# A change to a kernel

A Trainium2 kernel in raw Bass. Each change is traced through the code before it is run; then its result is given, and at the end why.

## The inputs

From the reference program:

~~~python
D_MODEL = 1024
BATCH = 1
SEQ = 256
DEPTH = 1
N_HEADS = 8
QK_NOPE_DIM = 64
QK_ROPE_DIM = 32
V_HEAD_DIM = 64
Q_LORA_RANK = 256
KV_LORA_RANK = 256
ROPE_THETA = 10000.0
ATTN_WIDTH = N_HEADS * V_HEAD_DIM
Q_BLOCK = 128
FOURIER_GROUPS = 8
FOURIER_GROUP_DIM = 64
FOURIER_WIDTH = FOURIER_GROUPS * FOURIER_GROUP_DIM
N_BRANCHES = 2
N_EXPERT_GROUPS = 4
EXPERTS_PER_GROUP = 8
N_EXPERTS = N_EXPERT_GROUPS * EXPERTS_PER_GROUP
TOP_K_INNER = 2
D_EXPERT = 256
N_ADA = 6
EPS = 1e-6
IN_SIZES = (Q_LORA_RANK, KV_LORA_RANK, QK_ROPE_DIM, FOURIER_WIDTH, N_BRANCHES * D_MODEL)
IN_SPLITS = tuple(int(v) for v in np.cumsum(IN_SIZES)[:-1])
IN_COLS = int(sum(IN_SIZES))
DEPTH_2 = 2
GRID_W = 64
CTX_LEN = 256
HEAD_DIM = 64
NA_HEADS = D_MODEL // 2 // HEAD_DIM
NA_WIN_ROWS = 8
NA_WIN_COLS = 16
DIFF_HEAD_DIM = 64
DIFF_V_DIM = 2 * DIFF_HEAD_DIM
DIFF_HEADS = D_MODEL // 2 // DIFF_V_DIM
NA_WIDTH = NA_HEADS * HEAD_DIM
DIFF_QK_WIDTH = DIFF_HEADS * 2 * DIFF_HEAD_DIM
N_MOD = 9
def setup_inputs(seed=0):
    out = dict(first_inputs(seed))
    for name, value in second_inputs(seed + 1).items():
        if name != "x":
            out[name + "_2"] = value
    return out
def setup_inputs(seed=0):
    import zlib
    import numpy as np
    out = dict(_drawn_inputs(seed))
    spreads = {}
    factors = {'g_norm_mix': 8.0,
     'g_q_lat': 8.0,
     'g_kv_lat': 8.0,
     'b_gates': 8.0,
     'g_norm_ffn': 2.821,
     'b_router_group': 6.133,
     'b_router_expert': 8.0,
     'na_rpb_2': 6.134}
    for name, (base, spread) in spreads.items():
        noise = np.random.default_rng([zlib.crc32(name.encode()), seed]).standard_normal(out[name].shape)
        drawn = base * np.exp(spread * noise) if base else spread * noise
        out[name] = __import__('jax').numpy.asarray(drawn.astype(out[name].dtype))
    for name, factor in factors.items():
        out[name] = (out[name] * factor).astype(out[name].dtype)
    return out
~~~

## The kernel

This version passes the check below. Parts that the changes do not touch are left out, as marked.

~~~python
import concourse.bass as bass
from concourse import mybir
from contextlib import ExitStack
import numpy as np
P = 128
D = 1024
KD = D // P
S = 256
TB = S // P
EPS = 1e-6
H1, NOPE, ROPE, VD = 8, 64, 32, 64
QKD = NOPE + ROPE
# ... lines 13 to 19 left out
NA_H, DF_H, HD = 8, 4, 64
NKT = 2 * TB
# ... lines 22 to 52 left out
MOD_AT, _n = {}, 0
for _name, _c in (("first", 8), ("gates", 13), ("moe", 25), ("ctx_ff", FF_UNITS), ("ff00", FF_UNITS),
                  ("mixer", 5), ("ff01", FF_UNITS), ("ff10", FF_UNITS), ("cin", 6), ("ff11", 3)):
    MOD_AT[_name] = _n
# ... lines 57 to 74 left out
def build(nc, pages, mpages, acts, vecs, mbias, small):
# ... lines 76 to 78 left out
    with ctx:
# ... lines 80 to 82 left out
        def sem(name):
            if name not in sems:
                sems[name] = ctx.enter_context(nc.semaphore(name))
            return sems[name]
# ... lines 87 to 101 left out
        XR = sb("XR", [P, KD, S])
# ... lines 103 to 131 left out
        ST = sb("ST", [P, 32])
# ... lines 133 to 154 left out
        V1 = reg(8448, TB, H1 * VD)
# ... lines 156 to 158 left out
        PT1 = XR[:, 4:8, :].rearrange("p (a b) t -> p a b t", a=2)
# ... lines 160 to 202 left out
        QA = reg(0, 4, S)
        KA = reg(1024, 4, 2 * S)
        VA = reg(3072, NKT, 512)
        P2 = reg(5120, 2, 2, 512)
        PROBA = reg(5120, 4, 512)
        PROBD = [P2[:, 0], P2[:, 1], CTf[:, 0:1024].rearrange("p (m t) -> p m t", m=2)]
        PT2 = reg(7168, 2, NKT, S)
# ... lines 210 to 250 left out
        s_modp = sem("mod_product")
        s_tile = sem("tile_done")
        s_fa = sem("act_read_tile")
        s_fd = sem("dve_read_tile")
        s_modev = sem("mod_taken")
# ... lines 256 to 271 left out
        tiles, order = {}, []
        freed = {"act": 0, "dve": 0}
        done = [0]
        def tile(name, n, banks, reader, page=None, own=None, free=None):
            for i in range(n):
                ends = page(i) if callable(page) else None if page is None else page + i
                if own is not None:
                    ready = own
                elif ends is None:
                    done[0] += 1
                    ready = (s_tile, done[0])
                else:
                    ready = (s_page, ends + 1)
                if free is not None:
                    rel = free(i)
                else:
                    freed[reader] += 1
                    rel = ({"act": s_fa, "dve": s_fd}[reader], freed[reader])
                b = banks[i % len(banks)]
                tiles[name, i] = (b, ready, rel)
                order.append((name, i))
# ... lines 293 to 315 left out
        turned(3)
        for q in range(2):
            tile(f"g{q}", 1, ((5, 2)[q],), "act", G_AT[q])
        for h in range(H1 + 3):
            if h == 2:
# ... lines 321 to 331 stand in the diff
            tile(f"g{q}", 1, ((1, 0)[(q - 3) % 2],), "act", G_AT[q])
        for half in range(2):
            for kind in range(2):
                for q in (2 * half, 2 * half + 1):
                    tile(f"br{'af'[kind]}{q}", 1, ((2, 3), (4, 5))[kind][q % 2:q % 2 + 1], "dve",
# ... lines 337 to 347 left out
        sums("acc_00", PA["ff00"] + FF_UNITS * UNIT_PAGES - 1)
        tile("kac0", 1, (4,), "act")
        tile("ss6", 1, (MISC,), "act")
        tile("kac1", 1, (5,), "act")
        tile("kax", 2, (0, 1), "act", page=PA["proj_a"])
# ... lines 353 to 369 stand in the diff
            tile(f"kb{'xc'[c]}{i}", 1, (((2, 3), (0, 1))[i][c],), ("dve", "act")[c], page=PA["proj_b"] + 2 + i if c else None)
        for q in range(2):
            tile(f"qb{q}", 1, (q,), "dve", PA["proj_b"] + q)
        turned2(0), key2(0, 0), turned2(1), key2(0, 1), key2(1, 0), turned2(2), key2(1, 1), turned2(3)
        tile("vb0", 2, (0, 1), "dve", page=lambda j: PA["proj_b"] + 4)
# ... lines 375 to 387 left out
        tile("sssub", 2, (0, 1), None, own=None, free=lambda i: (sem("sub_norm"), i + 1))
# ... lines 389 to 402 left out
        prev_free, last = {}, {}
        for key in order:
            b, _, rel = tiles[key]
            prev_free[key] = last.get(b)
            last[b] = rel
        def bank(name, i=0):
            return PS[tiles[name, i][0]]
        def opened(pe, name, i=0):
            if prev_free[name, i] is not None:
                pe.wait_ge(*prev_free[name, i])
            return bank(name, i)
        def filled(eng, name, i=0):
            eng.wait_ge(*tiles[name, i][1])
            return bank(name, i)
# ... lines 417 to 557 left out
            def link(ins):
                chain[0] += 1
                ins.then_inc(sem("pool_chain"), 1)
                pool.wait_ge(sem("pool_chain"), chain[0])
# ... lines 562 to 618 left out
        def _(pe):
# ... lines 620 to 633 left out
            def mod_product(m, i=0, nv=1):
                pe.wait_ge(s_macc, i * 2 + (m + 1))
                if m:
                    pe.wait_ge(s_modev, i * 2 + m)
# ... lines 638 to 643 left out
            def norm_chunk(n, c):
# ... lines 645 to 648 left out
                if c == NCH - 1:
                    last.then_inc(s_tile, 1)
# ... lines 651 to 660 left out
            def tile_page(ps, x, w, high, low):
                for k in range(KD):
# ... lines 663 to 668 left out
                    for h in range(2):
                        last = mm(ps[:, h * S:(h + 1) * S], w(0, k, h), x[1][:, k, :], start=False, stop=(k == KD - 1),
                                  skip_group_check=True)
# ... lines 672 to 685 left out
            def ff_pass(name, norm_of, between=()):
# ... lines 687 to 694 left out
                def unit(u, i, vectors):
# ... lines 696 to 709 left out
                    if vectors:
                        for at_unit, ss in MID_NORM[name]:
                            if u >= at_unit:
                                pe.wait_ge(*tiles[ss, 0][2])
# ... lines 714 to 721 left out
                    for j in range(2):
                        pe.wait_ge(s_hid, i * 4 + (2 * U + j + 3))
                        for b in range(KD):
                            last = down(b, j)
                            if u == n - 1 and j == 1 and b % 2 and b < KD - 1:
                                last.then_inc(s_tile, 1)
# ... lines 728 to 748 left out
            def row_turn(j):
                pe.wait_ge(sem("row_copied") if j < 3 else sem("last_row_copied"), j + 1 if j < 3 else 1)
                for b in range(2):
                    c = S + 2 * BY_PE[j] + b
                    last = mm(PS[MODB][:, c:c + 1], ROWS[j][:, b * P:(b + 1) * P], ONES[0:1, 0:1], start=True, stop=True,
                              skip_group_check=True)
                return last
            def column_sum(j):
                pe.wait_ge(sem("first_summed"), j + 1)
                for b in range(2):
                    c = S + 2 * BY_DVE[j] + b
                    mm(PS[MODB][:, c:c + 1], MACC[:, j // 2, j % 2, b * P:(b + 1) * P], ONES[:, 0:1], start=True, stop=True,
                       skip_group_check=True)
# ... lines 762 to 784 left out
            last.then_inc(s_tile, 1)
# ... lines 786 to 790 left out
            last.then_inc(s_tile, 1)
# ... lines 792 to 796 left out
            mm(ps[NOPE:QKD, 0:S], ROTA[NOPE:QKD, NOPE:QKD], KS[NOPE:QKD, :], start=True, stop=True).then_inc(s_tile, 1)
            def gate(q):
                linear(G_AT[q], opened(pe, f"g{q}"), Y)
            def up_query(t):
# ... lines 801 to 806 left out
                last.then_inc(s_tile if t < 3 else s_page, 1)
            def up_key(t):
# ... lines 809 to 814 left out
                last.then_inc(s_tile if t < 1 else s_page, 1)
            def turn_query(t):
                ps = opened(pe, f"rot{t}")
                pe.wait_ge(sem("q_sin"), t + 1)
                mm(ps[NOPE:QKD, :], ROTA[NOPE:QKD, NOPE:QKD], QS[NOPE:QKD, 2 * t:2 * t + 2, :].rearrange("p a t -> p (a t)"),
                   start=True, stop=True).then_inc(s_tile, 1)
# ... lines 821 to 831 left out
            w = shaped([a[:, 0:KL * H1 * VD] for a in arrived(UP_AT["uv"])], "p (k n) -> p k n", k=KL)
            for t in range(TB):
# ... lines 834 to 837 left out
                last.then_inc(s_tile if t < TB - 1 else s_page, 1)
# ... lines 839 to 843 left out
            def scores1(h):
# ... lines 845 to 847 left out
                for qb in range(TB):
                    last = mm(ps[:, qb * S:(qb + 1) * S], QK[:, h, qb * P:(qb + 1) * P], KH[:, h, :],
                              start=True, stop=True)
                last.then_inc(s_tile, 1)
            def turn1(h):
                ps = opened(pe, f"pt{h}")
                pe.wait_ge(sem("pn1"), h + 1)
                for kb in range(TB):
                    for qb in range(TB):
# ... lines 857 to 872 stand in the diff
                    for t in range(4):
                        tb, fp = t // 2, t % 2
                        ps = opened(pe, "fd", t)
                        for q in range(2):
                            last = mm(ps[:, q * S:(q + 1) * S], FT[:, 2 * fp + q, tb * P:(tb + 1) * P],
                                      DFTD[:].rearrange("p c n -> p (c n)"), start=True, stop=True)
# ... lines 879 to 890 stand in the diff
            for t in range(2):
                ps = opened(pe, "fs", t)
                for q in range(2):
                    ft = 2 * t + q
                    for c in range(4):
                        last = mm(ps[:, q * S:(q + 1) * S], U2[:, c // 2, c % 2, ft * P:(ft + 1) * P],
                                  DFTS[:, c // 2, c % 2, :], start=(c == 0), stop=(c == 3))
                last.then_inc(s_tile, 1)
# ... lines 899 to 901 left out
            for half in range(2):
                for kind, x in ((0, [a[:, 0:4, :] for a in YC]), (1, [a[:, 4:8, :] for a in YC])):
                    if half == 0:
                        pe.wait_ge(*((sem("at_done"), 4), (sem("fo_done"), 2))[kind])
                    for q in (2 * half, 2 * half + 1):
                        ps = opened(pe, f"br{'af'[kind]}{q}")
                        last = linear(BR_AT + 2 * half + kind, ps, x, k_tiles=4, wcol=512, off=(q % 2) * S, inc=(q % 2 == 1))
                        if q % 2 == 0:
                            last.then_inc(s_tile, 1)
# ... lines 911 to 926 left out
            def logits():
                ps = opened(pe, "rt")
                for k in range(KD):
                    pe.wait_ge(s_yf, KD + k + 1)
                    last = mm(ps[0:NG + NEXP, 0:S], WRT[:, k, :], XS[:, k, :], start=(k == 0), stop=(k == KD - 1),
                              skip_group_check=True)
                last.then_inc(s_tile, 1)
            def turn_logits():
# ... lines 935 to 938 left out
                last.then_inc(s_tile, 1)
# ... lines 940 to 944 left out
            def ranks():
# ... lines 946 to 948 left out
                mm(ps[:, 0:2 * NG], TRI, OH.rearrange("p t g -> p (t g)"), start=True, stop=False, skip_group_check=True)
                mm(ps[:, NG:2 * NG], ONES[:], OH[:, 0, :], start=False, stop=True, skip_group_check=True)
                mm(ps[:, 2 * NG:3 * NG], ONES[:], OH[:, 0, :], start=True, stop=False, skip_group_check=True)
                mm(ps[:, 2 * NG:3 * NG], ONES[:], OH[:, 1, :], start=False, stop=True, skip_group_check=True)\
                    .then_inc(sem("ranked"), 1)
            def gather(j, r):
# ... lines 955 to 963 left out
                for k in range(4):
                    for t in range(TB):
                        last = mm(ps[:, k * P:(k + 1) * P], YT[:, t, (4 * r + k) * P:(4 * r + k + 1) * P], EM[j % 2][:, t, :],
                                  start=(t == 0), stop=(t == TB - 1), skip_group_check=True)
                last.then_inc(s_gat, 1)
            def aux(j):
# ... lines 970 to 978 left out
                for t in range(TB):
                    last = mm(ps[:, S:S + NE8], EM[j % 2][:, t, :], CW8[:, t, :], start=(t == 0), stop=(t == TB - 1),
                              skip_group_check=True)
                last.then_inc(s_aux, 1)
            def to_tokens(ps, slots, r):
                for b in range(2):
                    k = 2 * r + b
                    for j in slots:
                        for part in OS[j]:
                            last = mm(ps[:, b * S:(b + 1) * S], part[:, k * P:(k + 1) * P], ET[:, j % 3, :],
                                      start=(j == slots[0] and part is OS[j][0]), stop=(j == slots[-1] and part is OS[j][1]),
                                      skip_group_check=True)
# ... lines 991 to 999 left out
            def last_scatter():
                for r in range(4):
                    if r % 2 == 0:
                        pe.wait_ge(s_osl, 2 * (GSLOTS - 1) + r // 2 + 1)
                    to_tokens(opened(pe, "acc_moe", r), (GSLOTS - 1,), r).then_inc(s_tile, 1)
            def gate_up(t, half):
# ... lines 1006 to 1023 left out
                for k in range(KD):
# ... lines 1025 to 1027 left out
                    for part in range(2):
                        last = mm(out[:, part, :], x[0][:, k, :], low_of(u, part, k), start=False, stop=(k == KD - 1),
                                  skip_group_check=True)
# ... lines 1031 to 1047 left out
            def turn_hid(t):
# ... lines 1049 to 1052 left out
                if t in MOD_JOBS and t <= 15:
                    pe.wait_ge(s_modev, MOD_AT["moe"] + MOD_JOBS.index(t))
# ... lines 1055 to 1057 left out
            def down(t):
# ... lines 1059 to 1066 left out
                if u in SPLIT_DOWN:
# ... lines 1068 to 1070 left out
                    for j in range(2):
                        for n in range(2):
                            o, cols = PS[out_banks(slot_j)[n]][:, :], slice(n * 512, (n + 1) * 512)
                            mm(o, HTH[:, j, :], wh[j][:, cols], start=False, stop=False, skip_group_check=True)
                            mm(o, HTL[:, j, :], wh[j][:, cols], start=False, stop=False, skip_group_check=True)
                            last = mm(o, HTH[:, j, :], wl[j][:, cols], start=False, stop=(u % NE8 == NE8 - 1 and j == 1),
                                      skip_group_check=True)
# ... lines 1078 to 1080 left out
                for j in range(2):
                    for n in range(2):
                        last = mm(PS[out_banks(slot_j)[n]][:, :], HTT[:, j, :], w[:, j * D + n * 512:j * D + n * 512 + 512],
                                  start=(u % NE8 == 0 and j == 0), stop=(u % NE8 == NE8 - 1 and j == 1), skip_group_check=True)
# ... lines 1085 to 1127 left out
            def mid_norm(name, u, n):
                pe.wait_ge(s_modev, MOD_AT[name] + u - 1)
# ... lines 1130 to 1132 left out
            mod_product(MOD_AT["mixer"] - 1)
            linear(PA["proj_a"], opened(pe, "kac0"), YC, inc=False, ready=lambda k: y_ready(5, k)).then_inc(s_tile, 1)
            norm(6)
            linear(PA["proj_a"] + 1, opened(pe, "kac1"), YC, inc=False).then_inc(s_tile, 1)
# ... lines 1137 to 1148 left out
            mod_product(MOD_AT["mixer"])
            for q in range(2):
                linear(QA_AT[q], opened(pe, "qa", q), Y)
            mod_product(MOD_AT["mixer"] + 1)
            value(VA_AT[1], opened(pe, "va1x"), Y, s_tile)
            def turn2(name, semn, a, src):
                ps = opened(pe, name)
                pe.wait_ge(sem(semn), a + 1)
                for kt in range(NKT):
                    last = nc.tensor.transpose(ps[:, kt * P:(kt + 1) * P], src[:, kt * P:(kt + 1) * P], IDENT[:])
# ... lines 1159 to 1191 stand in the diff
                for q in range(2):
                    last = mm(ps[:, q * S:(q + 1) * S], ROTB[:], BS[:, t, q, :], start=True, stop=True)
                last.then_inc(s_tile, 1)
            def key2(i, c):
                last = linear(PA["proj_b"] + 2 + i, opened(pe, f"kb{'xc'[c]}{i}"), (Y, YC)[c], inc=(c == 1))
                if c == 0:
                    last.then_inc(s_tile, 1)
            pe.wait_ge(sem("in_mid"), 16 * N_MID)
            for q in range(2):
                linear(PA["proj_b"] + q, opened(pe, f"qb{q}"), Y)
# ... lines 1202 to 1209 left out
            mod_product(MOD_AT["mixer"] + 2)
            value(PA["proj_b"] + 4, opened(pe, "vb0", 0), Y, None)
            value(PA["proj_b"] + 4, opened(pe, "vb0", 1), YC, s_page)
            value(PA["proj_b"] + 5, opened(pe, "vb1x"), Y, s_tile)
            mod_product(MOD_AT["mixer"] + 3)
            def subnorm_sum(t):
                ps = opened(pe, "sssub", t)
                pe.wait_ge(sem("sub_sq"), t + 1)
                for c in range(4):
                    last = mm(ps[:, c:c + 1], XR[:, 2 * t + c // TB, c % TB * P:(c % TB + 1) * P], ONES[:, 0:1],
                              start=True, stop=True, skip_group_check=True)
                last.then_inc(s_tile, 1)
            for a in range(DF_N + 3):
                if a < DF_N:
                    h, qb = a // TB, a % TB
                    if a == 0:
                        pe.wait_ge(sem("rope2"), 1)
                        pe.wait_ge(s_fa, tiles["kbc1", 0][2][1])
                    for mp in range(2):
                        o = HD * mp
                        ps = opened(pe, f"sd{2 * a + mp}")
                        mm(ps[:, :], QA[o:o + HD, h, qb * P:(qb + 1) * P], KA[o:o + HD, h, :],
                           start=True, stop=True).then_inc(s_tile, 1)
                if a == 1:
                    value(PA["proj_b"] + 5, opened(pe, "vb1c"), YC, s_page)
                if 2 <= a < DF_N + 2:
                    turn2(f"ptd{a - 2}", "pn3", a - 2, PROBD[(a - 2) % 3][:, 0, :])
                if a >= 3:
                    b = a - 3
                    h, qb = b // TB, b % TB
                    if qb == 1:
                        if h == 0:
                            pe.wait_ge(s_fd, tiles["vb1c", 0][2][1])
                        ps = opened(pe, f"od{h}")
                        pe.wait_ge(sem("pt3"), b + 1)
                        for kt in range(NKT):
                            last = mm(ps[:, 0:S], VA[:, kt, h * P:(h + 1) * P], PT2[:, h % 2, kt, :],
                                      start=(kt == 0), stop=(kt == NKT - 1))
                        last.then_inc(s_tile, 1)
                if a == DF_N + 2:
                    subnorm_sum(0)
            def subnorm_spread(t):
                pe.wait_ge(sem("sub_diagonal"), t + 1)
                mm(bank("sssub", t)[:, :], ONES[:], RT[:], start=True, stop=True, skip_group_check=True)\
                    .then_inc(sem("sub_spread"), 1)
            def out_half(q, half):
                w = shaped(arrived(PA["aout"] + q), "p (k n) -> p k n", k=KD)
                ps = opened(pe, "aout", q) if half == 0 else bank("aout", q)
# ... lines 1258 to 1309 left out
        def _(act):
            f = nc.scalar.activation
            chain = [0]
            def link(ins):
                chain[0] += 1
                ins.then_inc(s_ac, 1)
                act.wait_ge(s_ac, chain[0])
# ... lines 1317 to 1322 left out
            def norm_squares(n, source=None, page=None):
# ... lines 1324 to 1327 left out
                for c in range(NCH):
                    if source is not None:
                        act.wait_ge(s_fd, tiles[source, c][2][1])
# ... lines 1331 to 1349 left out
            def split(p, i=0):
# ... lines 1351 to 1353 left out
                f(WH[:, p % SLOTS, :], raw[:, p % SLOTS, :], ACT.Copy).then_inc(s_hi, 1)
# ... lines 1355 to 1378 left out
            def soft_exp(out, ps, bias, total):
                return f(out, ps, ACT.Exp, bias=bias, accum_out=total)
# ... lines 1381 to 1389 left out
            def row_copy(j):
                act.wait_ge(sem("row_summed"), j + 1)
                f(ROWS[j], PS[1 + j][0:1, 0:FU], ACT.Copy).then_inc(sem("row_copied"), 1)
# ... lines 1393 to 1403 left out
            ps = filled(act, "q")
            f(XR[:, 0:KL, :], ps[:, :].rearrange("p (a t) -> p a t", a=2), ACT.Square).then_inc(sem("lat_sq"), 1)
            after(PA["win_q"])
            ps = filled(act, "kv")
            f(XR[:, KL:2 * KL, :], ps[:, :].rearrange("p (a t) -> p a t", a=2), ACT.Square).then_inc(sem("lat_sq"), 1)
            ps = filled(act, "sslat")
# ... lines 1410 to 1415 left out
            def gates(qs):
                for q in qs:
                    ps = filled(act, f"g{q}")
# ... lines 1419 to 1425 left out
            def exp1(h):
                act.wait_ge(sem("mx1"), h + 1)
                ps = bank(f"s{h}")
                for qb in range(TB):
                    c = 4 * (h % 2) + qb
                    last = soft_exp(PROB1[h % 3][:, qb, :], ps[:, qb * S:(qb + 1) * S], ST[:, c:c + 1], ST[:, c + 2:c + 3])
                last.then_inc(sem("exp1"), 1)
            def copy1(h):
# ... lines 1434 to 1443 stand in the diff
            for q in range(4):
                after(BR_AT + q)
            norm(1, "wout", PA["wout"])
            after(PA["wout"] + 3)
            def state_norm():
                norm_result(3)
                norm_squares(4)
            def expert_split(u, part):
# ... lines 1452 to 1454 left out
                f(PAIRH[u % 2][:, part, :], expert_raw(u, part), ACT.Copy).then_inc(s_mhi, 1)
            def gathered_hi(j, r):
                act.wait_ge(s_gat, 2 * j + r + 1)
                ps = PS[gather_bank(j, r)]
                f(XGH[j][:, 4 * r:4 * r + 4, :], ps[:, :].rearrange("p (k n) -> p k n", k=4), ACT.Copy).then_inc(s_xh, 1)
            def hid_copy(t):
# ... lines 1461 to 1463 left out
                f(HTH if t in SPLIT_JOBS else HTT, PS[TURN][:, 0:2 * P].rearrange("p (j n) -> p j n", j=2), ACT.Copy)\
                    .then_inc(s_ght, 1)
            def down_split(u):
# ... lines 1467 to 1469 left out
                for j in range(2):
                    last = f(down_high(u)[j], down_page(u)[:, j * D:(j + 1) * D], ACT.Copy)
                last.then_inc(sem("expert_down_high"), 1)
            def out_copy(j):
# ... lines 1474 to 1476 left out
                for n in range(2):
                    f(OS[j][0][:, n * 512:(n + 1) * 512], PS[out_banks(j)[n]][:, :], ACT.Copy).then_inc(s_os, 1)
            for a in range(4):
                act.wait_ge(sem("tokens_turned"), a + 1)
                f(YT[:, a // 2, (a % 2) * 512:(a % 2) * 512 + 512], PS[1 + a][:, :], ACT.Copy).then_inc(sem("tokens_copied"), 1)
# ... lines 1482 to 1484 left out
            def split_halves(part):
                act.wait_ge(*expert_in(0, part))
                for half in range(2):
                    cols = slice(half * PAGE // 2, (half + 1) * PAGE // 2)
                    f(PAIRH[0][:, part, cols], expert_raw(0, part)[:, cols], ACT.Copy)\
# ... lines 1490 to 1549 left out
            def queries(base):
                for q in range(2):
                    free(f(QA[:, 2 * q:2 * q + 2, :], two(filled(act, "qa", q)), ACT.Copy, scale=HD ** -0.5), "qa", q)
                    after(base + q)
            def key_half(nm, i, q, c):
                free(f(KA[:, 2 * q:2 * q + 2, c * S:(c + 1) * S], two(filled(act, nm, i)), ACT.Copy), nm, i)
            key_half("kac0", 0, 0, 1)
            norm_result(6)
            key_half("kac1", 0, 1, 1)
            for q in range(2):
                key_half("kax", q, q, 0)
                after(PA["proj_a"] + q)
            after(VA_AT[0])
# ... lines 1563 to 1580 stand in the diff
            for q in range(2):
                key_half(f"kbc{q}", 0, q, 1)
                after(PA["proj_b"] + 2 + q)
            def sub_squares(t):
                act.wait_ge(s_fd, tiles[f"od{2 * t + 1}", 0][2][1])
                if t == 0:
                    act.wait_ge(sem("na_split"), 1)
                f(XR[:, 2 * t:2 * t + 2, :], MG[:, 2 * t:2 * t + 2, :], ACT.Square).then_inc(sem("sub_sq"), 1)
            def sub_root(t):
                f(ST[:, 16 + 4 * t:20 + 4 * t], filled(act, "sssub", t)[:, 0:4], ACT.Sqrt, bias=EPSC[:, 0:1], scale=1.0 / P)\
                    .then_inc(sem("sub_root"), 1)
            after(PA["proj_b"] + 4)
            for a in range(DF_N + 2):
                if a < DF_N:
                    for mp in range(2):
                        act.wait_ge(sem("mx3"), 2 * a + mp + 1)
                        c = 4 * (a % 2) + mp
                        soft_exp(PROBD[a % 3][:, mp, :], bank(f"sd{2 * a + mp}")[:, :], ST[:, c:c + 1], ST[:, c + 2:c + 3])\
                            .then_inc(sem("exp3"), 1)
                if a >= 2:
                    b = a - 2
                    ps = filled(act, f"ptd{b}")
                    h, qb = b // TB, b % TB
                    f(PT2[:, h % 2, :, qb * P:(qb + 1) * P], ps[:, :].rearrange("p (a t) -> p a t", a=NKT), ACT.Copy)\
# ... lines 1605 to 1619 left out
            for q in range(4):
                free(f(CG[:, 2 * q:2 * q + 2, :], two(filled(act, f"cg{q}")), ACT.Copy), f"cg{q}")
# ... lines 1622 to 1634 left out
        def _(dve):
            v = nc.vector
            chain = [0]
            def link(ins):
                chain[0] += 1
                ins.then_inc(s_dc, 1)
                dve.wait_ge(s_dc, chain[0])
            def free(ins, name, i=0):
                assert tiles[name, i][2][0] == s_fd
                ins.then_inc(s_fd, 1)
# ... lines 1645 to 1667 left out
            def mod_take(m, i=0, nv=1):
# ... lines 1669 to 1671 left out
                v.tensor_tensor(cols(MODT), mod_bank(m, i)[:, S:S + 4].rearrange("p (b v) -> p b v", v=2)[:, :, 0:nv], cols(MB),
                                ALU.add).then_inc(s_modev, 1)
# ... lines 1674 to 1676 left out
            def norm_coef(n):
                dve.wait_ge(*tiles[f"ss{n}", 0][2])
                v.reciprocal(RT[:, 0:S], RT[:, 0:S]).then_inc(s_ri, 1)
# ... lines 1680 to 1779 left out
            v.memset(ST[:, 26:27], 0.0).then_inc(s_macc, len(FIRST))
# ... lines 1781 to 1784 left out
            v.tensor_tensor(MODT[:, 0:16, 0], PS[MODB][:, S:S + 16], MB[:, 0:16, 0], ALU.add).then_inc(s_modev, len(FIRST))
            dve.wait_ge(s_modev, MOD_AT["gates"])
# ... lines 1787 to 1793 left out
            dve.wait_ge(*tiles["kr", 0][2])
            v.memset(ST[:, 28:29], 0.0).then_inc(sem("kr_sin"), 1)
            dve.wait_ge(*tiles["sslat", 0][2])
# ... lines 1797 to 1825 left out
            def turned(t):
                ps, k = filled(dve, f"rot{t}"), slice(2 * t, 2 * t + 2)
                dve.wait_ge(*tiles[f"qh{t}", 0][2])
# ... lines 1829 to 1845 left out
            dve.wait_ge(*tiles["rotk", 0][2])
# ... lines 1847 to 1849 left out
            dve.wait_ge(*tiles["rot3", 0][2])
            v.memset(ST[:, 31:32], 0.0).then_inc(sem("rope1"), 1)
            mod_step(10, (0,))
            mod_step(11, (0,))
            def max1(h):
                ps = filled(dve, f"s{h}")
                c = 4 * (h % 2)
                v.tensor_reduce(ST[:, c:c + 2], two(ps), AX.X, ALU.max, negate=True).then_inc(sem("mx1"), 1)
# ... lines 1858 to 1864 left out
            for h in range(H1 + 4):
# ... lines 1866 to 1881 left out
                if h >= 4:
                    if (h - 4) % 2 == 1:
                        pr = (h - 4) // 2
                        free(split(filled(dve, f"o{pr}")[:, 0:S], OPERANDS["yc"], pr), f"o{pr}")
            dve.wait_ge(s_fd, tiles["o3", 0][2][1])
            v.memset(ST[:, 31:32], 0.0).then_inc(sem("at_done"), 4)
# ... lines 1888 to 1890 left out
            dve.wait_ge(*tiles["fs", 1][2])
            v.memset(ST[:, 30:31], 0.0).then_inc(sem("fo_done"), 2)
# ... lines 1893 to 1898 left out
            dve.wait_ge(s_fa, tiles["g7", 0][2][1])
            dve.wait_ge(s_modev, 12)
# ... lines 1901 to 1917 left out
            dve.wait_ge(s_modev, MOD_AT["moe"] - 1)
# ... lines 1919 to 1936 left out
            dve.wait_ge(*tiles["rtt", 0][2])
# ... lines 1938 to 2066 left out
            for t in range(NJOB):
# ... lines 2068 to 2095 left out
                if j > 1 and 1 <= e <= 4:
                    if e == 1 and j == 2:
                        dve.wait_ge(s_modev, (ADA + 48) // 2)
# ... lines 2099 to 2122 left out
            mod_take(MOD_AT["mixer"] - 1)
            norm(6)
            dve.wait_ge(sem("in_mid"), 16 * N_MID)
            for h in range(NA_H):
                last = v.tensor_tensor(bias_of(h), bias_of(h), MASK[:].unsqueeze(1).broadcast_to([P, 6, GRID]), ALU.add)
            link(last)
            def take_value(name, i, q, c):
                free(v.tensor_copy(VA[:, 2 * c:2 * c + 2, q * S:(q + 1) * S], two(filled(dve, name, i))), name, i)
            mod_sum(MOD_AT["mixer"], (1,))
            take_value("va0", 0, 0, 0)
            take_value("va0", 1, 0, 1)
# ... lines 2134 to 2162 stand in the diff
                ps, scale = filled(dve, name), HD ** -0.5 if t < 2 else 1.0
                x = QA[:, 2 * t:2 * t + 2, :] if t < 2 else KA[:, 2 * (t - 2):2 * (t - 2) + 2, 0:S]
                v.scalar_tensor_tensor(out=BS[:, t, :, :], in0=two(ps), scalar=scale, in1=CSB[:, 1:2, :].broadcast_to([P, 2, S]),
                                       op0=ALU.mult, op1=ALU.mult).then_inc(sem("b_sin"), 1)
                free(v.scalar_tensor_tensor(out=x, in0=two(ps), scalar=scale, in1=CSB[:, 0:1, :].broadcast_to([P, 2, S]),
                                            op0=ALU.mult, op1=ALU.mult), name)
                dve.wait_ge(*tiles[name, 0][2])
            def turned2(t):
                ps = filled(dve, f"rotb{t}")
                x = QA[:, 2 * t:2 * t + 2, :] if t < 2 else KA[:, 2 * (t - 2):2 * (t - 2) + 2, 0:S]
# ... lines 2173 to 2178 left out
            mod_sum(MOD_AT["mixer"] + 2, (1,))
# ... lines 2180 to 2182 left out
            dve.wait_ge(*tiles["rotb3", 0][2])
            v.memset(ST[:, 31:32], 0.0).then_inc(sem("rope2"), 1)
            mod_step(MOD_AT["mixer"] + 3)
            take_value("vb0", 0, 0, 0)
            take_value("vb0", 1, 0, 1)
            mod_take(MOD_AT["mixer"] + 3)
            take_value("vb1x", 0, 1, 0)
            def maxd(a):
                for mp in range(2):
                    ps = filled(dve, f"sd{2 * a + mp}")
                    c = 4 * (a % 2) + mp
                    v.tensor_reduce(ST[:, c:c + 1], ps[:, :], AX.X, ALU.max, negate=True).then_inc(sem("mx3"), 1)
            def normd(a):
                c = 4 * (a % 2)
                dve.wait_ge(sem("exp3"), 2 * a + 2)
                link(v.reciprocal(ST[:, c + 2:c + 4], ST[:, c + 2:c + 4]))
                prob = PROBD[a % 3]
                link(v.tensor_scalar(prob[:, 1, :], prob[:, 1, :], ST[:, c + 3:c + 4], LAMT[:, 4:5], ALU.mult, ALU.mult))
                v.scalar_tensor_tensor(out=prob[:, 0, :], in0=prob[:, 0, :], scalar=ST[:, c + 2:c + 3],
                                       in1=prob[:, 1, :], op0=ALU.mult, op1=ALU.subtract)\
                    .then_inc(sem("pn3"), 1)
            for a in range(DF_N + 4):
# ... lines 2205 to 2208 left out
                if a == 1:
                    split(XR[:, 0:4, :], OPERANDS["y"], slice(0, 4)).then_inc(sem("na_split"), 1)
                    take_value("vb1c", 0, 1, 1)
                if a >= 4 and (a - 4) % 2 == 1:
                    h = (a - 4) // 2
                    free(v.tensor_copy(MG[:, h, :], filled(dve, f"od{h}")[:, 0:S]), f"od{h}")
            for t in range(2):
                k, root = slice(2 * t, 2 * t + 2), ST[:, 16 + 4 * t:20 + 4 * t]
                dve.wait_ge(sem("sub_root"), t + 1)
                link(v.reciprocal(root, root))
# ... lines 2219 to 2224 left out
                link(v.scalar_tensor_tensor(out=MG[:, k, :], in0=MG[:, k, :], scalar=LAMT[:, 5:6], in1=two(bank("sssub", t)),
                                            op0=ALU.mult, op1=ALU.mult))
                split(MG[:, k, :], OPERANDS["y"], slice(4 + 2 * t, 6 + 2 * t)).then_inc(sem("sub_norm"), 1)
            dve.wait_ge(*tiles["od3", 0][2])
            residual("aout", (HT, modcol(MOD0 + 40)))
            norm(7)
            mod_sum(MOD_AT["mixer"] + 4, (1,))
# ... lines 2232 to 2250 left out
            for q in range(4):
                ps = filled(dve, f"ch{q}")
                dve.wait_ge(*tiles[f"cg{q}", 0][2])
                free(v.tensor_tensor(UU[:, 2 * q:2 * q + 2, 1:S + 1], two(ps), CG[:, 2 * q:2 * q + 2, :], ALU.mult), f"ch{q}")
                dve.wait_ge(*tiles[f"ch{q}", 0][2])
# ... lines 2256 to 2389 left out
~~~

## The check

Each version is built for the chip and then run in the instruction-level simulator with its race detector on. The run must end, and the outputs must be finite and agree with the reference within bounds. A version can fail by a data race, a semaphore race, a deadlock, NaN or inf, wrong values, a read of memory that it has not written, or a refusal by the build. The simulator fills memory that was never written with NaN and refuses most reads of bytes that still belong to an earlier tile.

## Change 1, to the kernel above

~~~diff
--- before.py
+++ after.py
@@ -321,11 +321,11 @@
                 tile("fd", 4, (3, 4, 5, 2), "dve")
             if h < H1:
                 tile(f"s{h}", 1, ((0, 1)[h % 2],), None, free=lambda i, h=h: (sem("exp1"), h + 1))
+            if h >= 4 and h % 2 == 0:
+                tile(f"o{(h - 4) // 2}", 1, ((3, 7)[((h - 4) // 2) % 2],), "dve",
+                     own=(sem("o1_done"), (h - 4) // 2 + 1))
             if 2 <= h < H1 + 2:
                 tile(f"pt{h - 2}", 1, ((2, 5)[h % 2],), None, free=lambda i, h=h: (sem("pt1"), h - 1))
-            if h >= 3 and (h - 3) % 2 == 0:
-                tile(f"o{(h - 3) // 2}", 1, ((3, 7)[((h - 3) // 2) % 2],), "dve",
-                     own=(sem("o1_done"), (h - 3) // 2 + 1))
         tile("g2", 1, (0,), "act", G_AT[2])
         tile("fs", 2, (2, 3), "dve")
         for q in range(3, 8):
@@ -353,17 +353,22 @@
         tile("va0", 2, (2, 3), "dve", page=lambda j: VA_AT[0])
         tile("qa", 2, (0, 1), "act", page=lambda q: QA_AT[q])
         tile("va1x", 1, (4,), "dve")
-        NA_N = NA_H * TB
+        NA_PAIRS = NA_H // 2
+        NA_N = NA_PAIRS * TB
         for a in range(NA_N + 3):
             if a < NA_N:
-                tile(f"sa{a}", 1, ((0, 1, 7)[a % 3],), None, free=lambda i, a=a: (sem("exp2"), a + 1))
+                for side in range(2):
+                    tile(f"sa{2 * a + side}", 1, (((0, 1), (7, 6))[a % 2][side],), None,
+                         free=lambda i, a=a, side=side: (sem("exp2"), 2 * a + side + 1))
             if a == 1:
                 tile("va1c", 1, (5,), "dve", VA_AT[1])
+            if a >= 4 and a % 2 == 0:
+                tile(f"oa{(a - 4) // 2}", 1, ((4, 5)[((a - 4) // 2) % 2],), "dve",
+                     own=(sem("oa_done"), (a - 4) // 2 + 1))
             if 2 <= a < NA_N + 2:
-                tile(f"pta{a - 2}", 1, ((2, 3)[a % 2],), None, free=lambda i, a=a: (sem("pt2"), a - 1))
-            if a >= 3 and (a - 3) % 4 == 1:
-                tile(f"oa{(a - 3) // 4}", 1, ((4, 5)[((a - 3) // 4) % 2],), "dve",
-                     own=(sem("oa_done"), (a - 3) // 4 + 1))
+                for side in range(2):
+                    tile(f"pta{2 * (a - 2) + side}", 1, ((2, 3)[side],), None,
+                         free=lambda i, a=a, side=side: (sem("pt2"), 2 * (a - 2) + side + 1))
         def turned2(t):
             tile(f"rotb{t}", 1, ((4, 5)[t % 2],), "dve")
         def key2(i, c):
@@ -857,16 +862,15 @@
                         last = nc.tensor.transpose(ps[:, kb * S + qb * P:kb * S + (qb + 1) * P],
                                                    PROB1[h % 3][:, qb, kb * P:(kb + 1) * P], IDENT[:])
                 last.then_inc(s_tile, 1)
-            def pv1(h):
-                if h % 2 == 0:
-                    opened(pe, f"o{h // 2}")
-                ps = bank(f"o{h // 2}")
-                pe.wait_ge(sem("pt1"), h + 1)
-                o = VD * (h % 2)
+            def pv1(pair):
+                ps = opened(pe, f"o{pair}")
+                pe.wait_ge(sem("pt1"), 2 * pair + 2)
                 for kb in range(TB):
-                    last = mm(ps[o:o + VD, 0:S], V1[:, kb, h * VD:(h + 1) * VD], PT1[:, h % 2, kb, :],
-                              start=(kb == 0), stop=(kb == TB - 1), skip_group_check=True)
-                return last
+                    for side in range(2):
+                        h = 2 * pair + side
+                        last = mm(ps[VD * side:VD * (side + 1), 0:S], V1[:, kb, h * VD:(h + 1) * VD], PT1[:, side, kb, :],
+                                  start=(kb == 0), stop=(kb == TB - 1), skip_group_check=True)
+                last.then_inc(sem("o1_done"), 1)
             for h in range(H1 + 3):
                 if h == 2:
                     pe.wait_ge(s_fd, tiles["f", 1][2][1])
@@ -879,12 +883,10 @@
                         last.then_inc(s_tile, 1)
                 if h < H1:
                     scores1(h)
+                if h >= 4 and h % 2 == 0:
+                    pv1((h - 4) // 2)
                 if 2 <= h < H1 + 2:
                     turn1(h - 2)
-                if h >= 3:
-                    last = pv1(h - 3)
-                    if (h - 3) % 2 == 1:
-                        last.then_inc(sem("o1_done"), 1)
             gate(2)
             mod_product(12)
             pe.wait_ge(s_fd, tiles["fd", 3][2][1])
@@ -1159,33 +1161,32 @@
                 last.then_inc(s_tile, 1)
             for a in range(NA_N + 3):
                 if a < NA_N:
-                    h, qb = a // TB, a % TB
-                    o = HD * (h % 2)
+                    pair, qb = a // TB, a % TB
                     if a == 0:
                         pe.wait_ge(s_fa, tiles["qa", 1][2][1])
-                    ps = opened(pe, f"sa{a}")
-                    mm(ps[:, :], QA[o:o + HD, h // 2, qb * P:(qb + 1) * P], KA[o:o + HD, h // 2, :],
-                       start=True, stop=True).then_inc(s_tile, 1)
+                    ps = [opened(pe, f"sa{2 * a + side}") for side in range(2)]
+                    for side in range(2):
+                        rows = slice(HD * side, HD * (side + 1))
+                        mm(ps[side][:, :], QA[rows, pair, qb * P:(qb + 1) * P], KA[rows, pair, :],
+                           start=True, stop=True).then_inc(s_tile, 1)
                 if a == 1:
                     value(VA_AT[1], opened(pe, "va1c"), YC, s_page)
+                if a >= 4 and a % 2 == 0:
+                    pair = (a - 4) // 2
+                    if pair == 0:
+                        pe.wait_ge(s_fd, tiles["va1c", 0][2][1])
+                    ps = opened(pe, f"oa{pair}")
+                    pe.wait_ge(sem("pt2"), 4 * pair + 4)
+                    for kt in range(NKT):
+                        for side in range(2):
+                            h = 2 * pair + side
+                            last = mm(ps[HD * side:HD * (side + 1), 0:S], VA[:, kt, h * HD:(h + 1) * HD], PT2[:, side, kt, :],
+                                      start=(kt == 0), stop=(kt == NKT - 1), skip_group_check=True)
+                    last.then_inc(sem("oa_done"), 1)
                 if 2 <= a < NA_N + 2:
-                    turn2(f"pta{a - 2}", "pn2", a - 2, PROBA[:, (a - 2) % 4, :])
-                if a >= 3:
-                    b = a - 3
-                    h, qb = b // TB, b % TB
-                    if qb == 1:
-                        if h == 0:
-                            pe.wait_ge(s_fd, tiles["va1c", 0][2][1])
-                        if h % 2 == 0:
-                            opened(pe, f"oa{h // 2}")
-                        ps = bank(f"oa{h // 2}")
-                        pe.wait_ge(sem("pt2"), b + 1)
-                        o = HD * (h % 2)
-                        for kt in range(NKT):
-                            last = mm(ps[o:o + HD, 0:S], VA[:, kt, h * HD:(h + 1) * HD], PT2[:, h % 2, kt, :],
-                                      start=(kt == 0), stop=(kt == NKT - 1), skip_group_check=True)
-                        if h % 2 == 1:
-                            last.then_inc(sem("oa_done"), 1)
+                    for side in range(2):
+                        b = 2 * (a - 2) + side
+                        turn2(f"pta{b}", "pn2", b, PROBA[:, b % 4, :])
             def turned2(t):
                 ps = opened(pe, f"rotb{t}")
                 pe.wait_ge(sem("b_sin"), t + 1)
@@ -1434,10 +1435,10 @@
                 ps = filled(act, f"pt{h}")
                 f(PT1[:, h % 2, :, :], ps[:, :].rearrange("p (a t) -> p a t", a=2), ACT.Copy).then_inc(sem("pt1"), 1)
             for h in range(H1 + 2):
+                if h >= 2:
+                    copy1(h - 2)
                 if h < H1:
                     exp1(h)
-                if h >= 2:
-                    copy1(h - 2)
             act.wait_ge(sem("lam_dot"), 1)
             f(LAMT[:, 2:4], LAMT[:, 0:2], ACT.Exp).then_inc(sem("lam_exp"), 1)
             gates(range(2, 8))
@@ -1563,18 +1564,18 @@
             queries(QA_AT[0])
             f(ST[:, 24:25], EPSC[:, 0:1], ACT.Exp)
             for a in range(NA_N + 2):
-                if a < NA_N:
-                    act.wait_ge(sem("mx2"), a + 1)
-                    c = 4 * (a % 2)
-                    soft_exp(PROBA[:, a % 4, :], bank(f"sa{a}")[:, :], ST[:, c:c + 1], ST[:, c + 2:c + 3])\
-                        .then_inc(sem("exp2"), 1)
-                if a >= 2:
-                    b = a - 2
-                    ps = filled(act, f"pta{b}")
-                    h, qb = b // TB, b % TB
-                    f(PT2[:, h % 2, :, qb * P:(qb + 1) * P], ps[:, :].rearrange("p (a t) -> p a t", a=NKT), ACT.Copy)\
-                        .then_inc(sem("pt2"), 1)
-                if a == 3:
+                for side in range(2):
+                    if a >= 2:
+                        qb = a % TB
+                        ps = filled(act, f"pta{2 * (a - 2) + side}")
+                        f(PT2[:, side, :, qb * P:(qb + 1) * P], ps[:, :].rearrange("p (a t) -> p a t", a=NKT), ACT.Copy)\
+                            .then_inc(sem("pt2"), 1)
+                    if a < NA_N:
+                        b, c = 2 * a + side, 4 * (a % 2) + side
+                        act.wait_ge(sem("mx2"), b + 1)
+                        soft_exp(PROBA[:, b % 4, :], bank(f"sa{b}")[:, :], ST[:, c:c + 1], ST[:, c + 2:c + 3])\
+                            .then_inc(sem("exp2"), 1)
+                if a == 2:
                     after(VA_AT[1])
             for q in range(2):
                 after(PA["proj_b"] + q)
@@ -2134,29 +2135,31 @@
             mod_step(MOD_AT["mixer"] + 1)
             mod_take(MOD_AT["mixer"] + 1)
             take_value("va1x", 0, 1, 0)
-            def maxa(a):
-                h, qb = a // TB, a % TB
-                ps = filled(dve, f"sa{a}")
-                c = 4 * (a % 2)
+            def maxa(a, side):
+                h, qb = 2 * (a // TB) + side, a % TB
+                ps = filled(dve, f"sa{2 * a + side}")
+                c = 4 * (a % 2) + side
                 link(v.tensor_tensor(ps[:, 0:S].rearrange("p (r c) -> p r c", c=GRID),
                                      ps[:, 0:S].rearrange("p (r c) -> p r c", c=GRID),
                                      bias_of(h)[:, 2 - 2 * qb:6 - 2 * qb, :], ALU.add))
                 v.tensor_reduce(ST[:, c:c + 1], ps[:, :], AX.X, ALU.max, negate=True).then_inc(sem("mx2"), 1)
             def norma(a):
                 c = 4 * (a % 2)
-                dve.wait_ge(sem("exp2"), a + 1)
-                link(v.reciprocal(ST[:, c + 2:c + 3], ST[:, c + 2:c + 3]))
-                v.tensor_scalar(PROBA[:, a % 4, :], PROBA[:, a % 4, :], ST[:, c + 2:c + 3], None, ALU.mult)\
-                    .then_inc(sem("pn2"), 1)
+                dve.wait_ge(sem("exp2"), 2 * a + 2)
+                link(v.reciprocal(ST[:, c + 2:c + 4], ST[:, c + 2:c + 4]))
+                for side in range(2):
+                    prob = PROBA[:, (2 * a + side) % 4, :]
+                    v.tensor_scalar(prob, prob, ST[:, c + 2 + side:c + 3 + side], None, ALU.mult).then_inc(sem("pn2"), 1)
             for a in range(NA_N + 4):
                 if a < NA_N:
-                    maxa(a)
+                    maxa(a, 0)
+                    maxa(a, 1)
                 if 1 <= a <= NA_N:
                     norma(a - 1)
                 if a == 1:
                     take_value("va1c", 0, 1, 1)
-                if a >= 4 and (a - 4) % 4 == 3:
-                    pr = (a - 4) // 4
+                if a >= 5 and a % 2 == 1:
+                    pr = (a - 5) // 2
                     free(v.tensor_copy(XR[:, pr, :], filled(dve, f"oa{pr}")[:, 0:S]), f"oa{pr}")
             def sines2(t):
                 name = f"qb{t}" if t < 2 else f"kbx{t - 2}"
~~~

### Trace

1. The hunks, in order.
   - Tile table, part one: `o{pair}` is declared at even h from 4, before `pt`; banks 3 and 7, `o1_done`.
   - Tile table, neighbourhood part: `NA_PAIRS` = 4 and `NA_N` = 8; two `sa` per trip on banks (0,1) or (7,6); `oa` at even a from 4 on banks 4/5; two `pta` on banks 2/3.
   - PE `pv1(pair)`: two heads interleaved, issued before `turn1`.
   - PE neighbourhood loop: two scores, one paired value product and two turns.
   - ACT: `copy1` before `exp1`; the same swap in the second loop; `after(VA_AT[1])` at a = 2.
   - DVE: `maxa(a, side)`, a paired reciprocal in `norma`, and `oa` taken at odd a from 5.

2. Does the `pv1` schedule match its tiles? Trips h = 4, 6, 8, 10 call pairs 0..3, and the table declares o0..o3 at the same trips. `range(H1 + 3)` ends at 10, so pair 3 is issued. `o1_done` rises once per pair to 4. DVE takes o0 at h = 5 and o3 at h = 11, inside `range(H1 + 4)`. The order of DVE releases is still o0..o3, then `fs`. The counts agree.

3. Can `copy1(2)` overwrite `PT1[:, 0]` while `pv1(0)` reads it? At h = 4 PE issues `pv1(0)`, then `turn1(2)`, whose last transpose raises `s_tile`. `copy1(2)` waits for that value. The Trainium skill (TensorE page) states that matmuls start and complete in program order, so `pv1(0)` has finished. At h = 5, `copy1(3)` follows `turn1(3)`, later still. Closed.

4. Do the interleaved accumulation groups clear each other? Side 0 writes partitions 0..63 and side 1 writes 64..127 of one bank. The Trainium skill's PSUM page puts zero regions at bank × quadrant and calls groups in different quadrants independent. Each side's `start` clears only its own two quadrants. The final matmul carries the increment and completes last.

5. Does `copy1` before `exp1` close a cycle? At h = 4, `copy1(2)` needs `turn1(2)`. That follows `scores1(4)`, which needs `exp1` ≥ 3, reached at ACT trip 2. It also follows `pv1(0)`, which needs `pt1` ≥ 2, reached at ACT trip 3. `pn1` ≥ 3 needs `exp1(2)`, also past. For h = 2, `turn1(0)` on bank 2 needs `fd` 3 released by DVE; the DVE lines that release it are left out. The printed lines show no cycle.

6. Neighbourhood ordering. `PROBA` has four slots, and exp b overwrites slot b % 4, last read by turn b-4. For a = 2, side 0, b = 4: ACT first waits for `pta0`, which is turn 0's increment, and then writes. Side 1 pairs `pta1` with b = 5. For a = 7, b = 14 and 15 follow `pta10` and `pta11`. The slots hold.
   `PT2[:, side]`: pair 0 is read at a = 4 before turns 4 and 5 are issued, so their copies come after the reads. `pt2` ≥ 4·pair + 4 gives 4, 8, 12, 16, and 16 copies exist. `oa_done` reaches 4, and DVE takes at a = 5, 7, 9, 11 within `range(12)`. These close too.

7. Statistics and counts. `ST` columns: for a even, maxima are 0,1 and sums 2,3; for a odd, 4,5 and 6,7. `norma(a-2)` precedes `maxa(a)` on DVE, and `exp2` for trip a waits for `mx2` of trip a, so sums are not overwritten early. `exp2` ≥ 2a + 2 covers both sides. The reciprocal is linked before its columns serve as scalars. `s_tile` order is sa, sa, pta, pta in both table and PE. `bias_of(h)` takes h = 2·(a // 2) + side, 0..7.

8. Is bank 6 free when `sa3` is written? The old scores used 0, 1 and 7. Now a = 1 gives `sa2` on 7 and `sa3` on 6. `MODB` is defined in left-out lines, so it must be located from users. `mod_take` adds from `mod_bank(m, i)[:, S:S + 4]`, a PSUM bank that is not a tile and therefore has no entry in `prev_free`. Before the loop PE runs `mod_product(MOD_AT["mixer"] + 1)`, then `value(... "va1x" ...)`; DVE runs `mod_take(MOD_AT["mixer"] + 1)`, then `take_value("va1x", ...)`.

9. Which bank can that be? In the passing code old `sa0`, `sa1`, `sa2` wrote 0, 1 and 7 with no preceding PE wait on this `mod_take`. Bank 4 takes `va1x` right after the product, and bank 5 takes `va1c` at a = 1. All five would overwrite the product before an ordered take. Banks 2 and 3 hold `va0`, with its own DVE readers, around the same products. Bank 6 appears in no printed tile near here. Elimination leaves the modulation product in bank 6, columns 256..259.

10. What orders PE's `sa3` after that take? Follow the waits. `va1x` waits for bank 4's earlier user, whose printed predecessor `kac0` is released by ACT. Trip 0 waits `s_fa` for `qa` 1, and `sa0` and `sa1` reuse the `qa` banks, also ACT releases. `sa2` and `sa3` wait for earlier tile users of 7 and 6, which can only be tiles declared before this take. No wait names `s_modev`. The next `s_modev` wait is `mod_product(MOD_AT["mixer"] + 2)`, after the loop. The first DVE result after the take that PE needs is `s_fd` for `va1c` or `pn2`, met after trip 1. Page work by DVE for `va1x` would precede the take, since `take_value` follows it directly.

11. Consequence. `sa3` has `start=True` over all 512 columns, so it writes columns 256..259 while `mod_take` may not have read them. It is a TensorE write against a VectorE read of the same bytes and bank. The Trainium skill's PSUM page makes that pairing a bank collision even without shared bytes.
    At the far end, `sa15` on bank 6 is consumed before `mod_product(... + 2)`: turn 15 waits `pn2` ≥ 16, which follows all exps. Only the entry to the loop is open.

12. Legality of the rest. `sa` pairs use rows 0..63 and 64..127 on different banks, so row tiles do not share a bank. Operands start at partitions 0 and 64. No new buffer is allocated.

13. Weighing. The rewritten pairing, slots and counters hold. The open place is the bank added to the scores: an unordered PE write against DVE's read of the modulation product. Its weak point is that `MODB` is inferred by elimination. The forecast is a data race reported at `sa3`, ahead of any wrong value.

Verdict before the run: it fails with a data race (chance of passing: 17 in 100).

### Result

The version failed with a data race.

~~~text
PsumBankConflict: PSUM bank conflict (core 0): PE WRITE(bank6) and the earlier DVE READ(bank6) both use PSUM bank 6, partitions 0-31, and nothing orders them: the earlier instruction is DVE instruction #1334 and engine PE is only synchronized with DVE instructions through #1333.
Prior Instruction I-17542 : DVE TensorTensor wait:S[mod_product]>=70 out=[dt.float32@MODT_set+276:[[416, 128], [2, 2]]] in=[dt.float32@bank6_set+256:[[512, 128], [2, 2]], dt.float32@MB_set+276:[[416, 128], [2, 2]]] op=AluOpType.add  update:S[mod_taken]++1
Current Instruction I-8483 :  PE Matmult out=[dt.float32@bank6_set:[[512, 128], [1, 512]]] in=[dt.float32@R_set+705536:[[11008, 64], [1, 512]], dt.float32@R_set+704640:[[11008, 64], [1, 128]]] start_tensor_calc=True stop_tensor_calc=True tile_size=(64, 128) tile_position=(64, 0)  update:S[tile_done]++1
~~~

## Trying a fix

Step 10 found this fault. The DVE read of `bank6_set+256`, instruction #1334 behind `mod_product` ≥ 70, is the `mod_take`; the conflicting PE write is odd-side `sa3`. PE needs that take's `s_modev` count before trip 1, the first trip to use bank 6.

~~~diff
--- before.py
+++ after.py
@@ -1165,4 +1165,6 @@
                     if a == 0:
                         pe.wait_ge(s_fa, tiles["qa", 1][2][1])
+                    if a == 1:
+                        pe.wait_ge(s_modev, MOD_AT["mixer"] + 2)
                     ps = [opened(pe, f"sa{2 * a + side}") for side in range(2)]
                     for side in range(2):
~~~

`mod_product(m)` waits for m takes, so the take of `MOD_AT["mixer"] + 1` brings `s_modev` to `MOD_AT["mixer"] + 2`. Its product precedes `va1x` on PE, and DVE takes it before any `maxa`, so no cycle appears. Later bank 6 scores follow on PE, and `pn2` ≥ 16 covers the exit. No tile or count changes. The remaining risk is a second fault in left-out lines that this stop hid, which seems modest. Chance of passing: 86 in 100.

The patched version passed the check.

The run confirms that the race is gone and that no second fault shows; the patched version was not run on a chip. The patch cures the fault by waiting for the add itself. It gives up the possible overlap of `sa2`, which writes bank 7, with that add. The wait could stand instead between the two score matmuls of trip 1, a placement that no run tested. The paired schedule stays whole.

## Why change 1 failed

The deciding rule is in the Trainium skill's PSUM page: a TensorE write and a VectorE read in one bank and quadrant have to be ordered. Before the change the scores used banks 0, 1 and 7, and the next bank 6 writer shown was a `mod_product` behind its own `s_modev` wait. On a chip an overlap raises `PSUM_COLLISION` and mostly returns wrong data. That was not run.

The trace in hindsight. Steps 8 to 11 decided it. Bank 6 in step 9 was an elimination, because the lines defining `MODB` and `mod_bank` are left out; the message confirms bank 6 and a read that starts at column 256. With `nv=1` the add takes only columns 256 and 258 of the four in `S:S + 4`.

Step 10 is false in "The first DVE result after the take that PE needs is `s_fd` for `va1c` or `pn2`". At a = 2, opening `sa4` on bank 0 waits `exp2` ≥ 1. ACT raises that only after DVE's `mx2` ≥ 1, and PE meets this wait before both named ones. It still comes after `sa3`, so the finding stands.

Step 5 left DVE's release of `fd` to unprinted lines; the patched version keeps that order and passes.

To carry over. When a change gives rotating tiles a further PSUM bank, look for users of that bank outside the tile table. Find what orders the first new write after their last access, and what orders their next access after the last use of the new tiles.
